# A change to a kernel

A Trainium2 kernel in raw Bass. Each change is traced through the code before it is run; then its result is given, and at the end why.

## The inputs

From the reference program:

~~~python
D_MODEL = 1024
BATCH = 1
SEQ = 256
DEPTH = 4
N_MIXERS = 3
N_CONV_LAYERS = (DEPTH + 2) // 3
N_POOL_LAYERS = (DEPTH + 1) // 3
N_ATTN_LAYERS = DEPTH // 3
CONV_WIDTH = 3
POOL_WINDOWS = (2, 4, 8, 16)
N_POOL_GROUPS = len(POOL_WINDOWS)
POOL_GROUP_CH = D_MODEL // N_POOL_GROUPS
HEAD_DIM = 128
N_HEADS = D_MODEL // (2 * HEAD_DIM)
Q_BLOCK = 128
NUM_BUCKETS = 32
MAX_DISTANCE = 128
D_FF = ((8 * D_MODEL // 3 + 255) // 256) * 256
EPS = 1e-6
DEPTH_2 = 2
D_MIX = D_MODEL
ATT_HEAD_DIM = 64
ATT_WIDTH = D_MIX // 2
ATT_HEADS = ATT_WIDTH // ATT_HEAD_DIM
DILATED_GROUPS = ((128, 1), (512, 4), (2048, 16))
ROPE_THETA = 500000.0
ROPE_DIM = ATT_HEAD_DIM // 4
MLSTM_WIDTH = D_MIX - ATT_WIDTH
MLSTM_HEADS = 4
MLSTM_HEAD_DIM = MLSTM_WIDTH // MLSTM_HEADS
MLSTM_CHUNK = 64
CONV_WIDTH_2 = 5
N_GATES = 4
IN_WIDTH = 3 * ATT_WIDTH + 4 * MLSTM_WIDTH + N_GATES * MLSTM_HEADS
D_FF_2 = ((8 * D_MODEL // 3 + 127) // 128) * 128
N_NORMS = 6
NORM_EPS = 1e-6
NEG_BIG = -1e30
def setup_inputs(seed=0):
    out = dict(first_inputs(seed))
    for name, value in second_inputs(seed + 1).items():
        if name != "x":
            out[name + "_2"] = value
    return out
def setup_inputs(seed=0):
    import zlib
    import numpy as np
    out = dict(_drawn_inputs(seed))
    spreads = {}
    factors = {'conv_b_2': 8.0}
    for name, (base, spread) in spreads.items():
        noise = np.random.default_rng([zlib.crc32(name.encode()), seed]).standard_normal(out[name].shape)
        drawn = base * np.exp(spread * noise) if base else spread * noise
        out[name] = __import__('jax').numpy.asarray(drawn.astype(out[name].dtype))
    for name, factor in factors.items():
        out[name] = (out[name] * factor).astype(out[name].dtype)
    return out
~~~

## The kernel

This version passes the check below. Parts that the changes do not touch are left out, as marked.

~~~python
from contextlib import ExitStack
import numpy as np
import concourse.bass as bass
from concourse import mybir
F32 = mybir.dt.float32
F32R = mybir.dt.float32r
ALU = mybir.AluOpType
ACT = mybir.ActivationFunctionType
AX = mybir.AxisListType
P = 128
S = 256
H = S // P
D = 1024
KC = D // P
FF = 2816
W = 256
UNIT = KC * W
EPS = 1e-6
LO_RING = 6
HI_RING = 4
H_BUFFERS = 3
FFN_LAG = 3
QUIET_UNIT = 15
CONV_FIRST = (0, 3, 6, 9)
CONV_LAST = (2, 5, 8, 12)
CONV_DOWN = 11
CONV_BEFORE = (3, 6, 9, 13)
CONV_WITHIN = (5, 8, 11, 16)
FFN_STEPS = FF // W
LAMBDA_INIT = 0.8 - 0.6 * float(np.exp(-0.3 * 2))
BIG = 2.0 ** 99
NB = 32
# ... lines 33 to 38 stand in the diff
    t["ident"] = np.eye(P)
    t["fold"] = (i[:, None] % 16 == np.arange(16)[None, :])
    t["tri"] = np.stack([i[:, None] <= i[None, :], i[:, None] >= i[None, :], np.ones((P, P), bool)], 1)
    t["late"] = np.stack([i[:, None] > i[None, :], i[:, None] < i[None, :]], 1) * BIG
    half = 8
    freq = (np.float32(500000.0) ** (-np.arange(half, dtype=np.float32) / np.float32(half))).astype(np.float32)
    angle = np.arange(S, dtype=np.float32)[:, None] * freq[None, :]
    cos, sin = np.cos(angle).astype(np.float32), np.sin(angle).astype(np.float32)
    c, s = np.ones((P, S)), np.zeros((P, S))
    for m in range(P):
        d = m % 64
        if d < 2 * half:
            c[m], s[m] = cos[:, d % half], (-1 if d < half else 1) * sin[:, d % half]
    t["rotary"] = np.stack([c * 0.125, s * 0.125, c, s], 1)
    q = (np.arange(H)[None, :, None] * P + i[:, None, None])
    k = np.arange(S)[None, None, :]
    count = (abs(q - k) <= 64) * 1.0 + ((q - k) % 4 == 0) + ((q - k) % 16 == 0)
    t["log_count"] = np.where(count > 0, np.log(np.maximum(count, 1.0)), -BIG)
    tt = np.arange(S)
    windows = np.zeros((4, S, S), np.float32)
    for g, w in enumerate((2, 4, 8, 16)):
        lo, hi = np.maximum(tt - w // 2, 0), np.minimum(tt + w - 1 - w // 2, S - 1)
        inside = (tt[:, None] >= lo[None, :]) & (tt[:, None] <= hi[None, :])
        windows[g] = inside * (np.float32(1) / (hi - lo + 1).astype(np.float32))[None, :] - np.eye(S)
    t["windows"] = windows.reshape(4, H, P, S).transpose(2, 1, 0, 3)
    rel = np.arange(2 * S) - (S - 1)
    n = abs(rel)
    large = 8 + (np.log(np.maximum(n, 1).astype(np.float32) / 8) / np.float32(np.log(16)) * 8).astype(np.int32)
    bucket = np.where(rel > 0, 16, 0) + np.where(n < 8, n, np.minimum(large, 15))
    hot = np.zeros((P, 2 * S))
    hot[bucket, np.arange(2 * S)] = 1
    t["bucket"] = hot
    at, cols, parts = {}, 0, []
    for name, a in t.items():
# ... lines 73 to 75 left out
        parts.append(a)
    return at, np.ascontiguousarray(np.concatenate(parts, 1))
COUNT = {"conv": 16, "ffn": 3 * FFN_STEPS, "pool": 1, "attn": 16, "mix": 18}
ATTN_UNITS = [("v", 0), ("v", 1), ("v", 2), ("q", 0), ("k", 0), ("q", 1), ("k", 1), ("q", 2), ("k", 2),
              ("v", 3), ("q", 3), ("k", 3)]
ATTN_PARTS = {"q": 0, "k": 1024, "v": 2048}
MIX_UNITS = [("av", 0), ("mv", 0), ("aq", 0), ("ak", 0), ("aq", 1), ("ak", 1), ("mk", 0), ("mq", 0),
             ("mk", 1), ("mq", 1), ("av", 1), ("mv", 1), ("mo", 0), ("mo", 1)]
MIX_CONV_UNITS = [n for n, (part, c) in enumerate(MIX_UNITS) if part in ("mk", "mq")]
MIX_CONVS = [2 * (MIX_UNITS[n][0] == "mk") + MIX_UNITS[n][1] for n in MIX_CONV_UNITS]
MIX_PARTS = {"aq": 0, "ak": 512, "av": 1024, "mq": 1536, "mk": 2048, "mv": 2560, "mo": 3072}
MIX_LOADS = 8
OTHER_HALF = [m ^ 8 if m < 16 else m for m in range(32)]
def plan_stages():
    kinds = ["conv", "ffn", "pool", "ffn", "attn", "ffn", "conv", "ffn",
             "ffn", "mix", "ffn", "ffn", "mix", "ffn"]
    stages, u0 = [], 0
    for n, kind in enumerate(kinds):
        st = {"kind": kind, "n": n, "u0": u0, "half": n >= 8 and kind == "ffn"}
        if n < 8:
            st["layer"], st["norms"] = n // 2, (2 * (n % 2), 2 * (n % 2) + 1)
        else:
            st["layer"], st["norms"] = (n - 8) // 3, (2 * ((n - 8) % 3), 2 * ((n - 8) % 3) + 1)
        stages.append(st)
        u0 += COUNT[kind]
    return stages, u0
def block_units(u, i):
    if i < FFN_LAG:
        first = 2 * i
    elif i < FFN_STEPS - 1:
        first = 3 * i - 2
    else:
        first = 3 * i - 3
    down = 3 * i + 6 if i < FFN_STEPS - FFN_LAG - 1 else 2 * FFN_STEPS + i
    return u + first, u + first + 1, u + down
def h_slot(i):
# ... lines 112 to 117 stand in the diff
        inner = {st["u0"] + n for n in HALVED[st["kind"]]}
        for n in range(COUNT[st["kind"]]):
            u = st["u0"] + n
            loads.append(2 if u in inner else 1)
            fifth = n < {"attn": 3, "mix": 2}.get(st["kind"], COUNT[st["kind"]])
            free = range(HI_RING + 1 if fifth else HI_RING)
            s = min(free, key=lambda s: -1 if last[s] is None else last[s])
            slots.append(s)
            before.append(last[s])
            last[s] = u
    loaded = [16 * sum(loads[u % LO_RING:u + 1:LO_RING]) for u in range(len(loads))]
    return slots, before, loaded
class Seen:
    def __init__(self):
        self.n = {}
    def next(self, sem, k=1):
        self.n[sem.name] = self.n.get(sem.name, 0) + k
        return self.n[sem.name]
    def skip(self, sem, k):
        self.n[sem.name] = self.n.get(sem.name, 0) + k
    def now(self, sem):
        return self.n.get(sem.name, 0)
# ... lines 140 to 145 stand in the diff
        total_units = nxt[only]["u0"] if only < len(nxt) else total_units
    scratch = nc.dram_tensor("bias_scratch", [4, P, 2 * S + 1], F32, kind="Internal").ap()
    bias_line = nc.dram_tensor("bias_line", [4, 2 * S], F32, kind="Internal").ap()
    run_line = nc.dram_tensor("run_line", [4, 2, S], F32, kind="Internal").ap()
    def chunks(ap):
        return ap.rearrange("(c p) n -> p c n", p=P)
    def ffn_sources(st):
        if st["n"] < 8:
            i = st["layer"]
            return chunks(a["ffn_w_gate"][i]), chunks(a["ffn_w_up"][i]), a["ffn_w_down"][i]
        i, j = st["layer"], st["norms"][0] // 4
        w_in = chunks(a["ffn_w_in_2"][i, j])
        return w_in[:, :, 0:FF], w_in[:, :, FF:2 * FF], a["ffn_w_out_2"][i, j]
    def norm_gain(st, which):
        g = a["norm_g"] if st["n"] < 8 else a["norm_gain_2"]
        return g[st["layer"], st["norms"][which]]
    ctx = ExitStack()
    with ctx:
        def sb(name, shape, dt=F32, scope=ctx):
            return scope.enter_context(nc.sbuf_tensor(name, shape, dt))
        def sem(name):
            return ctx.enter_context(nc.semaphore(name))
# ... lines 168 to 174 stand in the diff
        xT_hi, xT_lo = xT[:, :, 0, :], xT[:, :, 1, :]
        gain_post = sb("gain_post", [P, D])
        gain_pre = sb("gain_pre", [P, D])
        squares = sb("squares", [P, 512])
        h_lo2 = sb("h_lo2", [P, 2, S], F32R)
        ident = sb("ident", [P, P])
        small = sb("small", [P, SMALL])
        minus_half = sb("minus_half", [P, 8])
        ssum = sb("ssum", [P, 8])
        mean = sb("mean", [P, 8])
        rstd = sb("rstd", [P, 8])
        with ExitStack() as g:
            rows_a = sb("rows_a", [P, P], scope=g)
            rows_b = sb("rows_b", [16, P], scope=g)
        with ExitStack() as g:
            sb("below_h", [P, 208], scope=g)
            h_hi = [sb(f"h_hi{i}", [P, 2, S], F32R, g) for i in range(2)]
            h_lo = [sb(f"h_lo{i}", [P, 2, S], F32R, g) for i in range(2)]
            gate = sb("gate", [P, 2, S], scope=g)
            h_full = sb("h_full", [P, 2, S], scope=g)
            u_pad = sb("u_pad", [P, 2, S + 2], scope=g)
            conv_a = sb("conv_a", [P, 2, S], scope=g)
            conv_b = sb("conv_b", [P, 2, S], scope=g)
# ... lines 198 to 204 stand in the diff
            sb("below_h_turned", [P, 3680], scope=g)
            h_turned = sb("h_turned", [P, 2, S], scope=g)
            sb("below_h_hi3", [P, 160], scope=g)
            h_hi.append(sb("h_hi3", [P, 2, S], F32R, g))
            h_lo.append(sb("h_lo3", [P, 2, S], F32R, g))
        with ExitStack() as g:
            pool_y = sb("pool_y", [P, H, D], scope=g)
            sb("below_windows", [P, D + 208], scope=g)
            windows = sb("windows", [P, H, 4, S], scope=g)
            pool_scale = sb("pool_scale", [P, D], scope=g)
        with ExitStack() as g:
            qT = sb("qT", [P, KC, S], scope=g)
            kT = sb("kT", [P, KC, S], scope=g)
            v_tok = sb("v_tok", [P, H, D], scope=g)
            bias = sb("bias", [P, 4, H, S], scope=g)
            probs = [sb(f"probs{i}", [P, H, S], scope=g) for i in range(4)]
            aT = [sb(f"aT{i}", [P, 2, S], scope=g) for i in range(2)]
            subln = sb("subln", [P, W], scope=g)
            lam_in = sb("lam_in", [P, 4, P], scope=g)
            lam_prod = sb("lam_prod", [P, P], scope=g)
            lam_prod2 = sb("lam_prod2", [P, P], scope=g)
            lam = sb("lam", [P, 6], scope=g)
            neg_max = sb("neg_max", [P, 4, H], scope=g)
            exp_sum = sb("exp_sum", [P, 4, H], scope=g)
            coef = sb("coef", [P, 2, 2, H], scope=g)
            o_sum = sb("o_sum", [P, 2, H], scope=g)
            o_mean = sb("o_mean", [P, 2, H], scope=g)
            o_rstd = sb("o_rstd", [P, 2, H], scope=g)
        with ExitStack() as g:
            mqk = sb("mqk", [P, 8, S], scope=g)
            v_ext = sb("v_ext", [P, H, 4, 130], scope=g)
            out_gate = sb("out_gate", [P, H, 512], scope=g)
            with ExitStack() as early:
                aqk = sb("aqk", [P, 8, S], scope=early)
            out_hi = sb("out_hi", [P, 4, S], F32R, g)
            out_lo = sb("out_lo", [P, 4, S], F32R, g)
# ... lines 241 to 247 stand in the diff
            rope_c = sb("rope_c", [P, 2, S], scope=g)
            rope_s = sb("rope_s", [P, 2, S], scope=g)
            cell_gain = sb("cell_gain", [P, 512], scope=g)
            rotary = sb("rotary", [P, 4, S], scope=g)
# ... lines 252 to 258 stand in the diff
            fold = sb("fold", [P, 16], scope=g)
            gates = sb("gates", [P, H, 2, 2, 4], scope=g)
            f_abs = sb("f_abs", [P, H, 2, 4], scope=g)
            f_exp = sb("f_exp", [P, H, 2, 4], scope=g)
            f_ln = sb("f_ln", [P, H, 2, 4], scope=g)
            logf = sb("logf", [P, H, 2, 4], scope=g)
            cum = sb("cum", [P, H, 2, 4], scope=g)
            src = sb("src", [P, H, 2, 4], scope=g)
            decay = sb("decay", [P, 2, 4, S + P], scope=g)
            m_col = sb("m_col", [P, H, 2, 4], scope=g)
            floor = sb("floor", [P, H, 2, 4], scope=g)
            wmat = [sb(f"wmat{i}", [P, S + P], scope=g) for i in range(2)]
            tri = wmat[0][:].rearrange("p (a n) -> p a n", a=3)
            den = sb("den", [P, 2, H], scope=g)
            den_max = sb("den_max", [P, 2, H], scope=g)
            den_inv = sb("den_inv", [P, 2, H], scope=g)
            cell_sum = sb("cell_sum", [P, 8], scope=g)
            cell_mean = sb("cell_mean", [P, 8], scope=g)
            cell_rstd = sb("cell_rstd", [P, 8], scope=g)
            a_prob = [sb(f"a_prob{i}", [P, H, S], scope=g) for i in range(3)]
            run_src = a_prob[0][0:4, :, :]
            run_max = a_prob[1][0:4, :, :]
            gate_parts = a_prob[2][0:32, :, :]
            a_probT = [sb(f"a_probT{i}", [P, 2, S], scope=g) for i in range(2)]
            wg = a_probT[1][:, 0, 0:KC * 16].rearrange("p (k n) -> p k n", k=KC)
            a_max = sb("a_max", [P, 3, H], scope=g)
            a_sum = sb("a_sum", [P, 3, H], scope=g)
            a_inv = sb("a_inv", [P, 3, H], scope=g)
        prod = h_full
# ... lines 288 to 293 stand in the diff
            return psum[:, b, :].rearrange("p (c n) -> p c n", c=2)
        def acc(h):
            return psum[:, 2 * h:2 * h + 2, :].rearrange("p b n -> p (b n)")
        raw_loaded = [sem(f"raw_loaded{i}") for i in range(LO_RING)]
        hi_ready = sem("hi_ready")
        lo_ready = sem("lo_ready")
        unit_used = sem("unit_used")
        x_loaded = [sem(f"x_loaded{h}") for h in range(H)]
        gain_post_loaded = sem("gain_post_loaded")
        gain_pre_loaded = sem("gain_pre_loaded")
        ident_loaded = sem("ident_loaded")
        first_gain_loaded = sem("first_gain_loaded")
        ones_ready = sem("ones_ready")
        half_squared = sem("half_squared")
        other_half_squared = sem("other_half_squared")
        gain_spread = sem("gain_spread")
        conv_rows_loaded = sem("conv_rows_loaded")
        bias_loaded = sem("bias_loaded")
        ss_ready = sem("ss_ready")
        rstd_ready = sem("rstd_ready")
        x_ready = sem("x_ready")
        xn_ready = sem("xn_ready")
        xnT_done = sem("xnT_done")
        xt_hi = sem("xt_hi")
        xt_ready = sem("xt_ready")
        in_read = sem("in_read")
        pair_done = sem("pair_done")
        gate_ready = sem("gate_ready")
        line_stored = sem("line_stored")
        prod_ready = sem("prod_ready")
        prodT_done = sem("prodT_done")
        hT_ready = sem("hT_ready")
# ... lines 326 to 335 left out
        mixer_loaded = sem("mixer_loaded")
# ... lines 337 to 376 left out
        def _(sp):
            def load(u, source):
                if u >= LO_RING:
                    sp.wait_ge(unit_used, u - LO_RING + 1)
                dst = raw[u % LO_RING][:].rearrange("p (c n) -> p c n", c=source.shape[1])
                sp.dma_start(dst, source).then_inc(raw_loaded[u % LO_RING], 16)
            def load_pair(u, sources, b):
                if u >= LO_RING:
                    sp.wait_ge(unit_used, u - LO_RING + 1)
                dst = raw[u % LO_RING][:].rearrange("p (c g n) -> p c g n", c=KC // 2, g=2)
                part = slice(b * KC // 2, (b + 1) * KC // 2)
                for g in range(2):
                    sp.dma_start(dst[:, :, g, :], sources[g][:, part, :]).then_inc(raw_loaded[u % LO_RING], 16)
# ... lines 390 to 401 left out
            for st in stages:
                u = st["u0"]
# ... lines 404 to 416 left out
                elif st["kind"] == "conv":
# ... lines 418 to 435 left out
                elif st["kind"] == "attn":
                    w_in, w_out = chunks(a["attn_w_qkv"][0]), a["attn_w_o"][0]
                    sources = [w_in[:, :, ATTN_PARTS[part] + c * W:ATTN_PARTS[part] + (c + 1) * W]
                               for part, c in ATTN_UNITS]
                    for i in range(12):
                        if i in HALVED["attn"]:
                            load_pair(u + i, sources[0:2], i)
                        else:
                            load(u + i, sources[i])
                    for i in range(4):
                        load(u + 12 + i, chunks(w_out[i * W:(i + 1) * W, :]))
                else:
                    w_in, w_out = chunks(a["mix_w_in_2"][st["layer"]]), a["mix_w_out_2"][st["layer"]]
                    sources = [w_in[:, :, MIX_PARTS[part] + c * W:MIX_PARTS[part] + (c + 1) * W]
                               for part, c in MIX_UNITS]
                    for i in range(14):
                        if i in HALVED["mix"]:
                            load_pair(u + i, sources[i - i % 2:i - i % 2 + 2], i % 2)
                        else:
                            load(u + i, sources[i])
                    for i in range(4):
                        load(u + 14 + i, chunks(w_out[i * W:(i + 1) * W, :]))
            for n in range(2 * H):
                h, c = n // 2, slice((n % 2) * 512, (n % 2) * 512 + 512)
                sp.wait_ge(x_ready, 2 * H * (len(stages) - 1) + n + 1)
                sp.dma_start(out[0, h * P:(h + 1) * P, c], X[:, h, c]).then_inc(stored, 16)
            sp.wait_ge(stored, 16 * 2 * H)
        @block.tensor
        def _(pe):
            seen = Seen()
            def three(dst, l_hi, l_lo, r_hi, r_lo, first, last, loose=False):
                pe.matmul(dst, l_hi, r_hi, start=first, stop=False, skip_group_check=loose)
                pe.matmul(dst, l_hi, r_lo, start=False, stop=False, skip_group_check=loose)
# ... lines 469 to 475 stand in the diff
                    cols = slice(c * P, (c + 1) * P)
                    for k in range(KC):
                        mm = three(pair(b)[:, c, :], hi[:, k, cols], lo[:, k, cols],
                                   xT_hi[:, k, :], xT_lo[:, k, :], k == 0, k == KC - 1)
# ... lines 480 to 486 stand in the diff
                    if k % 4 == 0:
                        pe.wait_ge(xt_hi, seen.next(xt_hi))
                    pe.matmul(dst, xT_hi[:, k, rows], hi[:, n, :], start=first and n == 0, stop=False)
                pe.wait_ge(lo_ready, u + 1)
                for n, k in enumerate(ks):
                    pe.matmul(dst, xT_hi[:, k, rows], lo[:, n, :], start=False, stop=False)
                for n, k in enumerate(ks):
                    if k % 4 == 0:
                        pe.wait_ge(xt_ready, seen.next(xt_ready))
                    mm = pe.matmul(dst, xT_lo[:, k, rows], hi[:, n, :], start=False,
                                   stop=last and n == len(ks) - 1)
                return mm
            def token_half(u, b, h, within=None):
                hi, lo = unit_there(u, KC)
                rows = slice(h * P, (h + 1) * P)
                for k in range(KC):
                    if within is not None and k == KC // 2:
                        within()
                    mm = three(pair(b)[:, h, :], xT_hi[:, k, rows], xT_lo[:, k, rows],
                               hi[:, k, :], lo[:, k, :], k == 0, k == KC - 1)
                return mm
            def feature_half(u, b, c):
                hi, lo = unit_there(u, KC)
                cols = slice(c * P, (c + 1) * P)
                for k in range(KC):
                    mm = three(pair(b)[:, c, :], hi[:, k, cols], lo[:, k, cols],
                               xT_hi[:, k, :], xT_lo[:, k, :], k == 0, k == KC - 1)
                return mm
            def pair_part(u, b, h, within=None):
                hi, lo = unit_there(u + b, KC // 2)
                rows = slice(h * P, (h + 1) * P)
                for n in range(KC // 2):
# ... lines 519 to 566 left out
                    for j in range(4):
                        k = 4 * b + j
                        mm = pe.transpose(bank(2 * h + b)[:, j * P:(j + 1) * P],
                                          Y[:, h, k * P:(k + 1) * P], ident[:])
                    mm.then_inc(xnT_done, 1)
            def follower(u):
                after = [st["kind"] for st in stages if st["u0"] > u]
                return after[0] if after else None
            def last_two(u, xs):
                out_half(u, *xs[0], 1, False, False).then_inc(unit_used, 1)
                if follower(u) is not None:
                    out_half(u + 1, *xs[1], 1, False, True,
                             between=lambda: transpose_rows(0, (0,))).then_inc(unit_used, 1)
                    transpose_rows(0, (1,))
                else:
                    out_half(u + 1, *xs[1], 1, False, True).then_inc(unit_used, 1)
            def last_three(u, xs):
                for n in range(2):
                    out_half(u + n, *xs[n], 1, False, False).then_inc(unit_used, 1)
                kind = follower(u)
                if kind == "ffn":
                    transpose_rows(0)
                out_half(u + 2, *xs[2], 1, False, True,
                         between=None if kind in ("ffn", "pool", None) else lambda: transpose_rows(0)
                         ).then_inc(unit_used, 1)
            def ffn(u):
                def part(i, b, h, rows_come=False, low_last=False):
                    v = block_units(u, i)[b]
                    dst = bank(4 + 2 * (i % 2) + h)
                    rows = slice(h * P, (h + 1) * P)
                    ks = range(b * KC // 2, (b + 1) * KC // 2)
                    if rows_come:
# ... lines 599 to 605 stand in the diff
                            pe.matmul(dst, xT_lo[:, k, rows], hi[:, n, :], start=False, stop=False)
                        pe.wait_ge(lo_ready, v + 1)
                        for n, k in enumerate(ks):
                            mm = pe.matmul(dst, xT_hi[:, k, rows], lo[:, n, :], start=False, stop=k == KC - 1)
                    else:
                        hi, lo = unit_there(v, KC // 2)
                        for n, k in enumerate(ks):
                            mm = three(dst, xT_hi[:, k, rows], xT_lo[:, k, rows],
                                       hi[:, n, :], lo[:, n, :], k == 0, k == KC - 1)
                    if h:
                        mm.then_inc(unit_used, 1)
                    elif b:
                        mm.then_inc(pair_done, 1)
                def down(i):
                    return h_hi[h_slot(i)], h_lo[h_slot(i)]
                def step_out(i):
                    pe.wait_ge(h_ready, seen.next(h_ready))
                    out_unit(block_units(u, i)[2], *down(i), i == 0)
                part(0, 0, 0, rows_come=True)
                part(0, 1, 0, rows_come=True)
                transpose_rows(1)
                part(1, 0, 0, low_last=True)
                part(0, 0, 1, rows_come=True)
                part(0, 1, 1, rows_come=True)
                if u == stages[1]["u0"]:
                    pe.wait_ge(bias_copied, seen.next(bias_copied))
                part(1, 0, 1)
                part(1, 1, 0)
                part(1, 1, 1)
                for i in range(2, FFN_STEPS):
                    if FFN_LAG <= i < FFN_STEPS - 1:
                        step_out(i - FFN_LAG)
# ... lines 638 to 652 left out
            def conv(u):
# ... lines 654 to 713 left out
            def attn(u):
# ... lines 715 to 784 left out
            def mix(u):
# ... lines 786 to 877 left out
                def pair_out(j):
# ... lines 879 to 885 left out
                    for k in range(2):
                        for n in range(2):
                            half = slice(64 * n, 64 * n + 64)
                            mm = pe.matmul(psum[half, 2 if j < 3 else 5, 0:S], av_pair[:, j, k, half],
                                           a_probT[n][:, k, :], start=k == 0, stop=k == 1, skip_group_check=True)
# ... lines 891 to 942 left out
                    mm.then_inc(xnT_done, 1)
                out_half(u + 15, *xs[1], 1, False, False).then_inc(unit_used, 1)
                pe.wait_ge(xt_ready, seen.next(xt_ready, 2))
                out_half(u + 16, *xs[2], 0, False, False)
                out_half(u + 17, *xs[3], 0, False, True).then_inc(acc_done, 1)
                last_two(u + 16, xs[2:])
                for s, k in ((in_read, 14), (rope_done, 4), (at_ready, 8), (head_ready, 4), (num_read, 8),
                             (mx_ready, 8), (xt_hi, 6)):
                    seen.skip(s, k)
            pe.wait_ge(ones_ready, seen.next(ones_ready))
            pe.wait_ge(first_gain_loaded, seen.next(first_gain_loaded, 16))
            for b in range(2):
                pe.matmul(bank(6 - b), Y[0:1, 1, 0:P], gain_post[0:1, b * 512:(b + 1) * 512],
                          start=True, stop=True).then_inc(gain_spread, 1)
            pe.wait_ge(ident_loaded, seen.next(ident_loaded, 16))
            transpose_rows(0)
            pe.wait_ge(conv_rows_loaded, seen.next(conv_rows_loaded, 16 * 3))
            pe.transpose(bank(7)[:, 0:P], rows_a[:], ident[:])
            pe.transpose(bank(7)[:, P:P + 16], rows_b[:], ident[0:16, 0:16]).then_inc(start_done, 1)
            for st in stages:
                {"ffn": ffn, "conv": conv, "pool": pool, "attn": attn, "mix": mix}[st["kind"]](st["u0"])
                if st["n"] == 0:
                    pe.wait_ge(bias_loaded, seen.next(bias_loaded, 16 * 2))
                    pe.matmul(bank(7)[0:4, :], relb[:], hot[:], start=True, stop=True).then_inc(start_done, 1)
        @block.scalar
        def _(act):
            seen = Seen()
            cursor = [0]
            squares_written = [0]
            def copy(dst, source, **kw):
                return act.activation(dst, source, ACT.Copy, **kw)
            def split(u):
# ... lines 975 to 981 stand in the diff
                    cursor[0] += 1
            def result_of(u):
                act.wait_ge(unit_used, u + 1)
            def load_gain(dst, st, which, loaded):
                g = norm_gain(st, which).rearrange("(a n) -> a n", a=1)
                act.dma_start(dst[:], g.broadcast_to([P, D])).then_inc(loaded, 16)
            def square_sum(source, col):
                if squares_written[0]:
                    act.wait_ge(ss_ready, squares_written[0])
                squares_written[0] += 1
                act.activation(squares[:, 0:source.shape[1]], source, ACT.Square, scale=1.0 / 32,
                               accum_out=ssum[:, col:col + 1]).then_inc(ss_ready, 1)
            def transposed(h):
                for b in range(2):
                    act.wait_ge(xnT_done, seen.next(xnT_done))
                    copy(xT_hi[:, 4 * b:4 * b + 4, h * P:(h + 1) * P],
                         bank(2 * h + b).rearrange("p (k n) -> p k n", k=4)).then_inc(xt_hi, 1)
            def ffn(st):
                u = st["u0"]
                end = u + COUNT["ffn"]
                b_prod = seen.now(prod_ready)
                for i in range(FFN_STEPS):
                    second = block_units(u, i)[1]
                    early = 1 if i == 0 else 0
                    advance(min(second + 5 - early, end + 2))
                    for h in range(H):
                        if i == 0:
                            act.wait_ge(rstd_ready, seen.next(rstd_ready))
                        else:
                            act.wait_ge(prod_ready, b_prod + 2 * i - 1 + h)
                        if h == 0:
                            act.wait_ge(pair_done, seen.next(pair_done))
# ... lines 1014 to 1019 left out
                    copy(h_hi[h_slot(i)][:], h_turned[:]).then_inc(hh_ready, 1)
                    advance(min(second + 7, end + 2))
                seen.skip(prod_ready, 2 * FFN_STEPS)
            def conv(st):
                u = st["u0"]
                seen.skip(pads_ready, 1)
                for i in range(D // W):
# ... lines 1027 to 1029 left out
                    copy(gate[:], psum[:, 4:6, 0:W] if i == 0 else pair(4)).then_inc(gate_ready, 1)
                    advance(u + CONV_WITHIN[i])
                    if i == 0:
                        act.wait_ge(prodT_done, seen.next(prodT_done))
                        copy(u_pad[:, :, 1:1 + S], pair(4)).then_inc(u_ready, 1)
                    act.wait_ge(full_ready, seen.next(full_ready))
                    copy(h_hi[i % H_BUFFERS][:], h_full[:]).then_inc(hh_ready, 1)
                seen.skip(prod_ready, 1)
            def pool(st):
                advance(st["u0"] + 3)
                for g in range(4):
                    act.wait_ge(xnT_done, seen.next(xnT_done))
                    copy(xT_hi[:, 2 * g:2 * g + 2, :], pair(4 + g)).then_inc(xt_hi, 1)
                if st is not stages[-1]:
                    load_gain(gain_pre, stages[st["n"] + 1], 0, gain_pre_loaded)
            def attn(st):
                u = st["u0"]
# ... lines 1047 to 1053 left out
                def turned(hd):
                    act.wait_ge(at_done, seen.next(at_done))
                    copy(aT[hd % 2][:], pair(0 if hd < 3 else 6)).then_inc(at_ready, 1)
# ... lines 1057 to 1064 left out
                def high_part(hd):
                    act.wait_ge(xnT_done, seen.next(xnT_done))
                    copy(xT_hi[:, 2 * hd:2 * hd + 2, :], pair(4 + hd % 2)).then_inc(xt_hi, 1)
# ... lines 1068 to 1070 left out
                for n in range(12):
# ... lines 1072 to 1076 left out
                    if part == "q":
                        e = copy(qT[:, 2 * c:2 * c + 2, :], b, scale=float(P) ** -0.5)
                    elif part == "k":
                        e = copy(kT[:, 2 * c:2 * c + 2, :], b)
                    elif n < 2:
                        e = copy(v_tok[:, n, 0:2 * W], bank(4 + n))
                    else:
                        e = copy(v_tok[:, :, c * W:(c + 1) * W], b)
# ... lines 1085 to 1105 left out
            def mix(st):
                u = st["u0"]
# ... lines 1108 to 1132 left out
                def heads_result(j):
                    act.wait_ge(pv_done, seen.next(pv_done))
                    copy(out_hi[:, j, :], psum[:, 2, 0:S]).then_inc(xt_hi, 1)
                def pair_result(n, h):
                    part, c = MIX_UNITS[n]
                    if part == "mo":
                        e = copy(out_gate[:, h, :], bank(4 + h))
                    else:
                        copy(av[h][:, 2 * c:2 * c + 2],
                             bank(4 + h)[:, 0:W].rearrange("p (j a n) -> p j a n", j=2, a=2))
                        e = copy(v_ext[:, h, 2 * c:2 * c + 2, 0:P],
                                 bank(4 + h)[:, W:2 * W].rearrange("p (d n) -> p d n", d=2))
                    e.then_inc(in_read, 1)
                def turned(hd):
                    act.wait_ge(at_done, seen.next(at_done))
                    copy(a_probT[hd % 2][:], pair(1 if hd < 7 else 4)).then_inc(at_ready, 1)
                advance(u + 3)
                for n in range(14):
# ... lines 1151 to 1165 left out
                    elif part in ("aq", "ak"):
                        if n >= 4:
                            act.wait_ge(rope_done, seen.next(rope_done))
                        e = copy(rope[(n - 2) % 2], b)
                    elif part in ("mq", "mk"):
# ... lines 1171 to 1175 left out
                        e = copy(cbuf[j % 2][:, :, 2:2 + S], b)
                    if 2 <= n < 10:
                        e.then_inc(in_read, 1)
                    if n == 1:
                        act.wait_ge(g_done, seen.next(g_done))
                        copy(gate_parts, pair(7)[0:32, :, :]).then_inc(gate_copied, 1)
# ... lines 1182 to 1213 left out
                copy(out_hi[:, 3, :], psum[:, 5, 0:S]).then_inc(xt_hi, 1)
                advance(u + 18)
                for b in range(2):
                    act.wait_ge(xnT_done, seen.next(xnT_done))
                    copy(xT_hi[:, 4 + 2 * b:6 + 2 * b, :], pair(6 + b)).then_inc(xt_hi, 1)
                seen.skip(rope_done, 2)
                seen.skip(g_done, 4)
            act.dma_start(gain_post[0:1, :], norm_gain(stages[0], 0).rearrange("(a n) -> a n", a=1)
# ... lines 1222 to 1239 left out
            load_gain(gain_post, stages[0], 1, gain_post_loaded)
            if len(stages) > 1:
                load_gain(gain_pre, stages[1], 0, gain_pre_loaded)
            for st in stages:
                {"ffn": ffn, "conv": conv, "pool": pool, "attn": attn, "mix": mix}[st["kind"]](st)
                end = st["u0"] + COUNT[st["kind"]]
                new = None if st is stages[-1] else stages[st["n"] + 1]
# ... lines 1247 to 1261 left out
                    if new is None:
                        continue
                    if h == 0:
                        if not later:
                            row_sums(0)
                        advance(end + 3)
                        if new["kind"] != "pool":
                            transposed(0)
                    elif later:
                        row_sums(0)
                if new is None:
                    continue
                if not later:
                    row_sums(1)
                if new["kind"] != "pool":
                    transposed(1)
                advance(end + 4)
                if later:
                    seen.skip(rstd_ready, 2)
                    row_sums(1)
                else:
                    seen.skip(rstd_ready, 4)
                load_gain(gain_post, new, 1, gain_post_loaded)
                if new["kind"] != "pool" and new is not stages[-1]:
                    load_gain(gain_pre, stages[new["n"] + 1], 0, gain_pre_loaded)
        @block.vector
        def _(dve):
            seen = Seen()
            cursor = [0]
            def link(ins):
                ins.then_inc(dve_step, 1)
                dve.wait_ge(dve_step, seen.next(dve_step))
            def f32(ap):
# ... lines 1295 to 1301 stand in the diff
                    split(cursor[0])
                    cursor[0] += 1
            def result_of(u):
                dve.wait_ge(unit_used, u + 1)
            def scaled_rows(h):
                if h == 0:
                    dve.wait_ge(gain_pre_loaded, seen.next(gain_pre_loaded, 16))
                for b in range(2):
                    c = slice(b * 512, (b + 1) * 512)
                    dve.tensor_tensor(Y[:, h, c], X[:, h, c], gain_pre[:, c], ALU.mult).then_inc(xn_ready, 1)
            def normed_rows(h):
                if h == 0:
                    dve.wait_ge(gain_pre_loaded, seen.next(gain_pre_loaded, 16))
                dve.wait_ge(rstd_ready, seen.next(rstd_ready))
                for b in range(2):
                    c = slice(b * 512, (b + 1) * 512)
                    dve.scalar_tensor_tensor(out=Y[:, h, c], in0=X[:, h, c], scalar=rstd[:, 2 + h:3 + h],
                                             in1=gain_pre[:, c], op0=ALU.mult, op1=ALU.mult).then_inc(xn_ready, 1)
            def transposed(h):
                for b in range(2):
                    dve.wait_ge(xt_hi, seen.next(xt_hi))
                    cols = slice(h * P, (h + 1) * P)
                    dve.tensor_tensor(xT_lo[:, 4 * b:4 * b + 4, cols],
                                      bank(2 * h + b).rearrange("p (k n) -> p k n", k=4),
                                      f32(xT_hi[:, 4 * b:4 * b + 4, cols]), ALU.subtract).then_inc(xt_ready, 1)
            def low_of_h(i, source):
                dve.wait_ge(hh_ready, seen.next(hh_ready))
                i = h_slot(i)
                dve.tensor_tensor(h_lo[i][:], source, f32(h_hi[i][:]), ALU.subtract).then_inc(h_ready, 1)
            def turn_product(products):
                dve.wait_ge(prod_ready, products)
                rows = prod.rearrange("p h (c n) -> p h c n", c=2)
# ... lines 1334 to 1340 left out
            def ffn(st):
                u = st["u0"]
                end = u + COUNT["ffn"]
                b_prod = 2 * FFN_STEPS * len([s for s in stages[:st["n"]] if s["kind"] == "ffn"])
                b_prod += len([s for s in stages[:st["n"]] if s["kind"] == "conv"])
# ... lines 1346 to 1374 left out
            def conv(st):
                u = st["u0"]
# ... lines 1377 to 1396 left out
            def pool(st):
                advance(st["u0"] + 3)
# ... lines 1399 to 1404 left out
            def attn(st):
                u = st["u0"]
# ... lines 1407 to 1478 left out
            def mix(st):
                u = st["u0"]
# ... lines 1481 to 1692 left out
            for st in stages:
                {"ffn": ffn, "conv": conv, "pool": pool, "attn": attn, "mix": mix}[st["kind"]](st)
                end = st["u0"] + COUNT[st["kind"]]
                new = None if st is stages[-1] else stages[st["n"] + 1]
                later = new is not None and new["kind"] == "ffn"
                if new is not None and new["kind"] == "mix":
# ... lines 1699 to 1712 left out
                for h in range(H):
# ... lines 1714 to 1745 left out
                    if h == 1 or st["kind"] not in ("attn", "mix"):
# ... lines 1747 to 1754 left out
        def _(pool):
# ... lines 1756 to 1779 left out
            def set_margins(st):
                if st["kind"] == "conv":
                    pool.memset(u_pad[:, :, 0:1], 0.0)
                    pool.memset(u_pad[:, :, S + 1:S + 2], 0.0).then_inc(pads_ready, 1)
                elif st["kind"] == "mix":
# ... lines 1785 to 1795 left out
            def load_constants(st):
# ... lines 1797 to 1800 left out
                elif kind == "attn":
# ... lines 1802 to 1807 left out
                elif kind == "mix":
# ... lines 1809 to 1823 left out
            set_margins(stages[0])
# ... lines 1825 to 1827 left out
            for st in stages:
                if st["kind"] == "attn":
# ... lines 1830 to 1832 left out
                elif st["kind"] == "mix":
# ... lines 1834 to 1836 left out
                new = None if st is stages[-1] else stages[st["n"] + 1]
# ... lines 1838 to 1842 left out
                if new is not None:
                    if st["n"] == 0:
# ... lines 1845 to 1847 left out
                        for hd in range(4):
                            pool.wait_ge(lo_ready, stages[1]["u0"] + 3 * (hd + 1))
# ... lines 1850 to 1852 left out
                    if st["n"] + 2 < len(stages) and stages[st["n"] + 1]["kind"] == "ffn":
                        pool.wait_ge(lo_ready, stages[st["n"] + 1]["u0"] + QUIET_UNIT)
                        load_constants(stages[st["n"] + 2])
# ... lines 1856 to 1878 left out
~~~

## The check

Each version is built for the chip and then run in the instruction-level simulator with its race detector on. The run must end, and the outputs must be finite and agree with the reference within bounds. A version can fail by a data race, a semaphore race, a deadlock, NaN or inf, wrong values, a read of memory that it has not written, or a refusal by the build. The simulator fills memory that was never written with NaN and refuses most reads of bytes that still belong to an earlier tile. The race detector takes semaphore waits and drains, with what follows from them, as order. Queue order serves between TensorE's matmuls and transposes, except in the row-tile case below; on another engine it does not order a compute instruction's write after an earlier compute instruction's read, whatever the distance. It also counts as data races, when nothing orders them, two engines on one PSUM bank and 32-partition quadrant, reads included; two matmuls from different row tiles of one tiling mode into one bank and quadrant; and two Pool instructions in which different Q7 cores both read or both write the same 16 partitions, the cores being counted from each operand's start partition. A wait on an engine's compute instruction covers its earlier compute instructions. Most reads of SBUF or PSUM bytes last written under another tensor's name are refused, padding included.

## Change 1, to the kernel above

~~~diff
--- before.py
+++ after.py
@@ -33,6 +33,8 @@
 CONV_ROWS = 48
 CONV2_ROWS = 80
 SMALL = 144
+ASIDE = 16
+NARROW = {"conv": (2, 3, 4, 5, 6, 7, 8, 9, 10, 12), "attn": tuple(range(2, 12)), "mix": tuple(range(2, 10)), "pool": (0,)}
 def shape_tables():
     t = {}
     i = np.arange(P)
@@ -112,6 +114,8 @@
     return H_BUFFERS if i == FFN_STEPS - 1 else i % H_BUFFERS
 HALVED = {"conv": (0, 1), "pool": (), "attn": (0, 1), "mix": (0, 1, 10, 11, 12, 13),
           "ffn": tuple(n for i in range(FFN_STEPS) for n in block_units(0, i)[:2])}
+def plan_narrow(stages):
+    return {st["u0"] + n for st in stages for n in NARROW.get(st["kind"], ())}
 def plan_units(stages):
     loads, slots, before, last = [], [], [], [None] * (HI_RING + 1)
     for st in stages:
@@ -140,6 +144,7 @@
 def build(nc, a, tab_at, tables, out, only=None):
     stages, total_units = plan_stages()
     hi_slot, hi_before, loaded_at = plan_units(stages)
+    narrow = plan_narrow(stages)
     if only:
         stages = stages[:only]
         nxt = plan_stages()[0]
@@ -168,7 +173,7 @@
         with ExitStack() as g:
             raw = [sb(f"raw{i}", [P, UNIT], scope=g) for i in range(LO_RING)]
         w_lo = [sb(f"w_lo{i}", [P, UNIT], F32R) for i in range(LO_RING)]
-        w_hi = [sb(f"w_hi{i}", [P, UNIT], F32R) for i in range(HI_RING)]
+        w_hi = [sb(f"w_hi{i}", [P, UNIT + 256], F32R) for i in range(HI_RING)]
         X = sb("X", [P, H, D])
         Y = sb("Y", [P, H, D])
         xT = sb("xT", [P, KC, 2, S], F32R)
@@ -198,7 +203,7 @@
             hot = sb("hot", [NB, 2 * S], scope=g)
             relb = sb("relb", [NB, 4], scope=g)
             bias_row = sb("bias_row", [4, 2 * S], scope=g)
-            sb("below_w_hi", [P, 2544], scope=g)
+            sb("below_w_hi", [P, 1520], scope=g)
             w_hi.append(sb("w_hi4", [P, UNIT], F32R, g))
             h_hi.append(sb("h_hi2", [P, 2, S], F32R, g))
             h_lo.append(h_lo2)
@@ -241,7 +246,6 @@
             cbuf = [sb(f"cbuf{i}", [P, 2, S + 4], scope=g) for i in range(2)]
             av_pair = sb("av_pair", [P, 4, H, P], scope=g)
             av = [av_pair[:, :, h, :].rearrange("p j (a n) -> p j a n", a=2) for h in range(H)]
-            sb("below_conv_tmp", [P, 512], scope=g)
             conv_tmp = sb("conv_tmp", [P, 2, S], scope=g)
             heads_out = sb("heads_out", [P, 4, S], scope=g)
             rope = [heads_out[:, 2 * i:2 * i + 2, :] for i in range(2)]
@@ -252,7 +256,6 @@
             sb("below_late", [P, P], scope=g)
             late = sb("late", [P, 2, P], scope=g)
             log_count = sb("log_count", [P, H, S], scope=g)
-            sb("below_wg", [P, 512], scope=g)
             wg_both = sb("wg_both", [P, KC, 2, 16], F32R, g)
             wg_hi, wg_lo = wg_both[:, :, 0, :], wg_both[:, :, 1, :]
             gbias = sb("gbias", [P, 16], scope=g)
@@ -288,6 +291,9 @@
         cell = Y[:, :, 0:512]
         cell_sq = Y[:, :, 512:D]
         psum = ctx.enter_context(nc.psum_tensor("psum", [P, 8, 512], F32))
+        def high(u):
+            off = ASIDE if hi_slot[u] < HI_RING and u in narrow else 0
+            return w_hi[hi_slot[u]][:, off:off + UNIT]
         def bank(b):
             return psum[:, b, :]
         def pair(b):
@@ -469,7 +475,7 @@
                 return pe.matmul(dst, l_lo, r_hi, start=False, stop=last, skip_group_check=loose)
             def unit_there(u, k):
                 pe.wait_ge(lo_ready, u + 1)
-                return [w.rearrange("p (k n) -> p k n", k=k) for w in (w_hi[hi_slot[u]][:], w_lo[u % LO_RING][:])]
+                return [w.rearrange("p (k n) -> p k n", k=k) for w in (high(u), w_lo[u % LO_RING][:])]
             def feature_unit(u, b):
                 hi, lo = unit_there(u, KC)
                 for c in range(2):
@@ -480,7 +486,7 @@
                 mm.then_inc(unit_used, 1)
             def arriving_rows(u, dst, h, ks, first, last):
                 hi, lo = [w.rearrange("p (k n) -> p k n", k=len(ks))
-                          for w in (w_hi[hi_slot[u]][:], w_lo[u % LO_RING][:])]
+                          for w in (high(u), w_lo[u % LO_RING][:])]
                 rows = slice(h * P, (h + 1) * P)
                 pe.wait_ge(hi_ready, u + 1)
                 for n, k in enumerate(ks):
@@ -599,7 +605,7 @@
                         mm = arriving_rows(v, dst, h, ks, b == 0, b == 1)
                     elif low_last:
                         hi, lo = [w.rearrange("p (k n) -> p k n", k=KC // 2)
-                                  for w in (w_hi[hi_slot[v]][:], w_lo[v % LO_RING][:])]
+                                  for w in (high(v), w_lo[v % LO_RING][:])]
                         pe.wait_ge(hi_ready, v + 1)
                         for n, k in enumerate(ks):
                             pe.matmul(dst, xT_hi[:, k, rows], hi[:, n, :], start=k == 0, stop=False)
@@ -975,7 +981,7 @@
                 act.wait_ge(raw_loaded[u % LO_RING], loaded_at[u])
                 if hi_before[u] is not None:
                     act.wait_ge(unit_used, hi_before[u] + 1)
-                copy(w_hi[hi_slot[u]][:], raw[u % LO_RING][:]).then_inc(hi_ready, 1)
+                copy(high(u), raw[u % LO_RING][:]).then_inc(hi_ready, 1)
             def advance(to):
                 while cursor[0] < min(to, total_units):
                     split(cursor[0])
@@ -1295,7 +1301,7 @@
                 return ap.bitcast(F32)
             def split(u):
                 dve.wait_ge(hi_ready, u + 1)
-                dve.tensor_tensor(w_lo[u % LO_RING][:], raw[u % LO_RING][:], f32(w_hi[hi_slot[u]][:]),
+                dve.tensor_tensor(w_lo[u % LO_RING][:], raw[u % LO_RING][:], f32(high(u)),
                                   ALU.subtract).then_inc(lo_ready, 1)
             def advance(to):
                 while cursor[0] < min(to, total_units):
~~~

### Trace

1. The hunks in order.
 - `ASIDE = 16` and `NARROW` are constants.
 - `plan_narrow` turns them into global unit numbers, and `narrow` is built before `stages` is cut by `only`.
 - `w_hi0..3` grow from `UNIT` to `UNIT + 256` floats.
 - `below_w_hi` goes from 2544 to 1520 floats.
 - `below_conv_tmp` and `below_wg`, 512 floats each, go from the mixer group.
 - `high(u)` selects a slot and an offset of 0 or 16.
 - Three PE reads, one ScalarE write and one VectorE read now use `high(u)`.
 - No semaphore, wait or PSUM bank changes.

2. Do the writer and readers of a unit agree on the offset? `copy(high(u), raw...)`, `f32(high(u))`, `unit_there`, `arriving_rows` and the `low_last` branch all call the same function of u. For conv u=2: slot 2, offset 16, window 16..2064 of 2304, inside the tensor. For conv u=4: slot 4, so offset 0 in the unwidened `w_hi4`. Every window is UNIT=2048 long, so `(k n)` still divides by 8 or 4. Sixteen floats are 64 bytes, a legal start by the Trainium skill's element alignment rule. This closes.

3. Can successive users of one slot with offsets 0 and 16 miss an ordering? ScalarE waits `unit_used >= hi_before[u] + 1` before it writes any part of the slot. That covers the PE's reads. VectorE's read of the former unit precedes its `lo_ready` increment, on which the PE waits, so `unit_used` implies it too. The read window equals the latest write window, so no stale bytes enter. This closes.

4. Does the total fit? The base after `w_hi` rises by 4 x 1024 = 4096 bytes. The mixer group, which is the deepest of the printed groups, loses 2 x 2048 = 4096 bytes. Its end stays where it was. The FFN group also loses 4096 bytes, and the pool and attention groups only rise by 4096. No limit is crossed through the deepest group.

5. The groups overlay one another from one base, so offsets are compared in floats from it, ignoring a few floats of padding. FFN group: `below_h` 208, `h_hi` pair to 1232, `h_lo` pair to 2256, `gate` to 2768, `h_full` to 3280, `u_pad` to 3796, `conv_a` 4308, `conv_b` 4820, `hot` 5332, `relb` 5336, `bias_row` 5848. Formerly `w_hi4` was 8392..10440. Now it is 7368..9416, `h_hi2` 9416..9928, a gap to 13608, `h_turned` to 14120, `h_hi3` and `h_lo3` 14280..15304.

6. Pool group: `windows` is 2048+1232 = 3280..5328 and `pool_scale` ends at 6352. Both lie under 7368. The early load beside an FFN does not meet the moved `w_hi4`. This closes.

7. Mixer group, whose constants can be loaded during an FFN: `mqk` 2048, `v_ext` 3088, `out_gate` 4112, `out_hi`/`out_lo` 6160, `cbuf` 7200, `av_pair` 7200..8224. Without the filler, `conv_tmp` ends at 8736, `heads_out` 9760, `rope_c`/`rope_s` 10784, `cell_gain` 11296, `rotary` 12320, `late` 12704, `log_count` 13216, `wg_both` 13472, `gbias` 13488, `fold` 13504. From `cell_gain` to `fold` all lies in the gap 9928..13608, and `cbuf` stays under 7368. These close.

8. `av_pair` does not close so. It formerly ended at 8224, below `w_hi4` at 8392. Now 7368..8224 belongs to both. Is slot 4 live when `av` is written? The planner allows it: `"mix": 2`, so units 0 and 1 may take slot 4. Slots run u%5 through u=82. Attention starts at u=83: 83, 84, 85 take 3, 4, 0; u=86..98 cycle 1, 2, 3, 0, ending in slot 1 at 98. From 99 the order is 4, 2, 3, 0, 1, through 33+16+33+33 = 115 units to u=213. The first mixer starts at u=214, and 115 % 5 = 0, so mixer unit 0 is in slot 4.

9. Mixer units 0 and 1 are a halved pair: each carries half of K for both `av` and `mv` columns, and the PE reads each, once for h=0 and again for h=1. `pair_result(n, h)` copies `av[h][:, 2*c:2*c+2]` separately per half, each with its own `in_read` increment. For c=0 and h=0 it writes j=0,1: 7200..7328 and 7456..7584. The second piece falls inside `w_hi4`. For h=1 it writes 7328..7456 and 7584..7712, partly inside as well.

10. Does a wait hold the h=0 copy until the PE has finished h=1 of unit 0? The act calls and their waits in 1151–1165 and the PE's order in `mix` are left out. The half-by-half form, and `pair_done` in the FFN, suggest a copy released when h=0 is summed, with h=1 of unit 0 still to be read. No printed line orders that write after the PE's last read of slot 4. The old layout needed no such order, since the bytes were disjoint.

11. Attention: `qT` 2048, `kT` 4096, `v_tok` 6144, `bias` 6144..8192, `probs` from 8192. The old `w_hi4` at 8392 cleared `bias` by 200 floats; now 7368..8192, 824 floats, are shared. `load_constants(stages[st["n"] + 2])` runs for attention at unit 15 of the preceding FFN, when slot 4 is still rewritten every fifth unit, and attention unit 1 (u=84) is in slot 4 too. The body of the attention branch (1802–1807) is left out, so whether `bias` is loaded there is not shown. If it is, the Pool-queue DMA writes into a live weight buffer, with only `lo_ready` waited on.

12. Do the removed fillers drop a wait? They are allocations only, so none goes with them.

13. Weighing. The offset view is consistent and the space total unchanged. The danger lies in the unadjusted tensors that rose by 1024 floats while `w_hi4` kept its absolute address: `bias` and `av_pair` now share bytes with it. Slot 4 is in use at both places. An unordered pair of accesses is the likely first failure, with a read under another tensor's name or wrong weights behind it. A pass would need hidden waits that hold the `av` copies and the bias load until slot 4 is finished. The forecast is a data race, with doubt because the deciding waits are not printed.

Verdict before the run: it fails with a data race (chance of passing: 30 in 100).

### Result

The version failed with a data race.

~~~text
RaceCondition: Single-core race (core 0)
READ(w_hi4) without proper synchronization with prior op WRITE(bias) that updates mixer_loaded to 128, but this READ only waited on mixer_loaded >= 32. The prior op is SDMA packets on SWDGE queue 0 (qPoolDynamic) engines 0,1,2,3,4,5,6,7,8,9,10,11,12,13,14,15 (#14 on engine 0).
Prior Instruction I-19218 :  PL DMACopy out=[dt.float32@bias_set:[[2048, 128], [512, 4], [1, 256]]] in=[dt.float32@bias_scratch_set+255:[[512, 128], [65664, 4], [1, 256]]] queue=qPoolDynamic mode=Copy oob_is_err=True cce_op=AluOpType.bypass single_packet=False ant_dge_precooked=False  update:S[mixer_loaded]+=16
Current Instruction I-3052 :  PE Matmult wait:S[lo_ready]>=65 out=[dt.float32@psum_set+3072:[[4096, 128], [1, 512]]] in=[dt.float32r@w_hi4_set:[[2048, 128], [1, 512]], dt.float32r@xT_set+2048:[[4096, 128], [1, 128]]] start_tensor_calc=False stop_tensor_calc=False tile_size=(128, 128) tile_position=(0, 0) 
~~~

## Trying a fix

Step 11 found it: `WRITE(bias)` at 6144..8192 meets `READ(w_hi4)` at 7368..9416. The read's `lo_ready>=65` is FFN unit 64, slot 4. Restoring `below_w_hi` clears `bias` and step 8's `av_pair`; `h_hi2` must then leave `cell_gain`'s 10784..11296.

~~~diff
--- before.py
+++ after.py
@@ -204,9 +204,9 @@
             relb = sb("relb", [NB, 4], scope=g)
             bias_row = sb("bias_row", [4, 2 * S], scope=g)
-            sb("below_w_hi", [P, 1520], scope=g)
+            sb("below_w_hi", [P, 2544], scope=g)
             w_hi.append(sb("w_hi4", [P, UNIT], F32R, g))
+            sb("below_h_turned", [P, 3168], scope=g)
             h_hi.append(sb("h_hi2", [P, 2, S], F32R, g))
             h_lo.append(h_lo2)
-            sb("below_h_turned", [P, 3680], scope=g)
             h_turned = sb("h_turned", [P, 2, S], scope=g)
             sb("below_h_hi3", [P, 160], scope=g)
~~~

`w_hi4` becomes 8392..10440, above `bias` and `av_pair` and below `cell_gain` at 10784. `h_hi2` starts at 13608, above `fold` at 13504; `h_lo3` ends at 15816, below the mixer group's unchanged end. New overlaps are `w_hi4` with `rope_s` and `h_hi2` with `src` and `decay`. Their writers probably follow the weight and FFN reads, but the left-out mixer lines leave some doubt. A pass is likely. Chance of passing: 80 in 100.

The patched version passed the check.

The run confirms that the patch passes the check (the patched version was not run on a chip). It cures the fault by separating the bytes and adds no wait; it gives up the cut of `below_w_hi`, and the widening stays. "must then leave" guesses at the left-out mixer loads.

## Why change 1 failed

The rule is that an access of the bytes that a DMA writes needs an order: here a wait on the DMA's completion semaphore, as in the message and the Trainium skill's DMA page, or a wait for the access on the issuing queue before the load. A matmul released by the same `lo_ready` count as the load has neither. Before the change 200 floats between `bias` and `w_hi4` made one needless. A chip would be harmed: the bias may replace weights being read, and units 69, 74, 79 and 84 write the same bytes again before attention is done (not run).

The trace in hindsight. The forecast was right. Step 11, resting on step 5's offsets, decided it, and both hold. It left the load open because the attention branch of `load_constants` is not printed; the message settles that `bias` is written there.

Steps 8 to 10 found a second overlap, `av_pair` with slot 4, but step 10 rested on left-out waits and a guess from the half-by-half form. The message stops at the earlier pair and does not settle that race (not run). The patched version does not have it: `av_pair` ends at 8224, below 8392.

To carry over. When a change moves overlaid buffers against one another, as when padding is cut so that one keeps its address while its base rises, recompute each moved buffer's overlap with every tensor of the other groups, and check which background loads and engine accesses of those tensors can run while it is in use, and what orders them.
